# A change to a kernel

A Trainium2 kernel in Tile for eight cores. Each change is traced through the code before it is run; then its result is given, and at the end why.

## The inputs

From the reference program:

~~~python
D_MODEL = 1024
BATCH = 1
SEQ = 512
DEPTH = 2
D_MIX = D_MODEL
SSD_WIDTH = D_MIX // 2
SSD_HEADDIM = 64
SSD_HEADS = SSD_WIDTH // SSD_HEADDIM
SSD_GROUPS = 2
SSD_HEADS_PER_GROUP = SSD_HEADS // SSD_GROUPS
SSD_STATE = 128
SSD_XBC = SSD_WIDTH + 2 * SSD_GROUPS * SSD_STATE
CONV_WIDTH = 4
CHUNK = 128
ATTN_WIDTH = D_MIX - SSD_WIDTH
DIFF_HEAD_DIM = 64
DIFF_HEADS = ATTN_WIDTH // (2 * DIFF_HEAD_DIM)
DIFF_V_DIM = 2 * DIFF_HEAD_DIM
ATTN_QK = DIFF_HEADS * 2 * DIFF_HEAD_DIM
ATTN_V = DIFF_HEADS * DIFF_V_DIM
Q_BLOCK = 128
ROPE_THETA = 10000.0
D_FF = -(-(8 * D_MODEL) // (3 * 256)) * 256
IN_SPLITS = (SSD_WIDTH, SSD_XBC, SSD_HEADS, ATTN_QK, ATTN_QK, ATTN_V)
D_IN_PROJ = SSD_WIDTH + SSD_XBC + SSD_HEADS + 2 * ATTN_QK + ATTN_V
ALPHA = (2 * DEPTH) ** 0.25
BETA = (8 * DEPTH) ** -0.25
N_MOD = 6
EPS = 1e-5
kernel_name = 'hymba_ssd_diffattn_deepnorm_adaln'
_drawn_inputs = setup_float32
def setup_float32(seed: int = 0) -> dict:
    key = jax.random.key(0)
    ks = jax.random.split(key, 22)
    f32 = jnp.float32
    L = DEPTH
    def nrm(k, shape, scale):
        return jax.random.normal(k, shape, f32) * scale
    x = nrm(ks[0], (BATCH, SEQ, D_MODEL), 1.0)
    c = nrm(ks[1], (BATCH, D_MODEL), 1.0)
    w_mod = nrm(ks[2], (L, D_MODEL, N_MOD * D_MODEL), 0.01)
    b_mod = nrm(ks[3], (L, N_MOD * D_MODEL), 0.01)
    w_in = nrm(ks[4], (L, D_MODEL, D_IN_PROJ), D_MODEL ** -0.5)
    conv_w = nrm(ks[5], (L, CONV_WIDTH, SSD_XBC), CONV_WIDTH ** -0.5)
    conv_b = nrm(ks[6], (L, SSD_XBC), 0.02)
    dt0 = jnp.exp(jax.random.uniform(ks[7], (L, SSD_HEADS), f32, math.log(1e-3), math.log(1e-1)))
    dt_bias = dt0 + jnp.log(-jnp.expm1(-dt0))
    a_log = jnp.log(jax.random.uniform(ks[8], (L, SSD_HEADS), f32, 1.0, 16.0))
    d_skip = 1.0 + nrm(ks[9], (L, SSD_HEADS), 0.02)
    ssd_norm_w = 1.0 + nrm(ks[10], (L, SSD_WIDTH), 0.02)
    lam_qk = nrm(ks[11], (L, 4, DIFF_HEAD_DIM), 0.1)
    attn_norm_w = 1.0 + nrm(ks[12], (L, DIFF_V_DIM), 0.02)
    w_out = nrm(ks[13], (L, D_MIX, D_MODEL), BETA * D_MIX ** -0.5)
    ln1_g = 1.0 + nrm(ks[14], (L, D_MODEL), 0.02)
    ln1_b = nrm(ks[15], (L, D_MODEL), 0.02)
    w_gate_up = nrm(ks[16], (L, D_MODEL, 2 * D_FF), D_MODEL ** -0.5)
    w_down = nrm(ks[17], (L, D_FF, D_MODEL), BETA * D_FF ** -0.5)
    ln2_g = 1.0 + nrm(ks[18], (L, D_MODEL), 0.02)
    ln2_b = nrm(ks[19], (L, D_MODEL), 0.02)
    return {'x': x, 'c': c, 'w_mod': w_mod, 'b_mod': b_mod, 'w_in': w_in,
            'conv_w': conv_w, 'conv_b': conv_b, 'dt_bias': dt_bias, 'a_log': a_log,
            'd_skip': d_skip, 'ssd_norm_w': ssd_norm_w, 'lam_qk': lam_qk,
            'attn_norm_w': attn_norm_w, 'w_out': w_out, 'ln1_g': ln1_g, 'ln1_b': ln1_b,
            'w_gate_up': w_gate_up, 'w_down': w_down, 'ln2_g': ln2_g, 'ln2_b': ln2_b}
def setup_float32(seed=0):
    import zlib
    import numpy as np
    out = dict(_drawn_inputs(seed))
    spreads = {}
    factors = {'b_mod': 3.553, 'conv_b': 5.262, 'd_skip': 8.0, 'ssd_norm_w': 8.0, 'attn_norm_w': 8.0}
    for name, (base, spread) in spreads.items():
        noise = np.random.default_rng([zlib.crc32(name.encode()), seed]).standard_normal(out[name].shape)
        drawn = base * np.exp(spread * noise) if base else spread * noise
        out[name] = __import__('jax').numpy.asarray(drawn.astype(out[name].dtype))
    for name, factor in factors.items():
        out[name] = (out[name] * factor).astype(out[name].dtype)
    return out
def setup_inputs():
    return {k: jnp.asarray(v).astype(jnp.bfloat16) for k, v in setup_float32(0).items()}
~~~

## The kernel

This version passes the check below. Parts that the changes do not touch are left out, as marked.

~~~python
import math
import numpy as np
import ml_dtypes
from concourse import mybir
import concourse.bass as bass
BF = mybir.dt.bfloat16
F32 = mybir.dt.float32
A = mybir.AluOpType
AF = mybir.ActivationFunctionType
AX = mybir.AxisListType
CH = [0, 3, 1, 2]
CK = [0, 1, 3, 2]
# ... lines 13 to 20 left out
def _consts():
# ... lines 22 to 36 left out
    cbf = np.concatenate([nmask, rot, cos, sin, es, tri, -tri], 1).astype(ml_dtypes.bfloat16)
# ... lines 38 to 64 left out
    return (ident.astype(ml_dtypes.bfloat16), cbf, cf, chalf.astype(ml_dtypes.bfloat16), cj)
def kernel(tc, ins, outs):
# ... lines 67 to 70 left out
    cbf_d = nc.inline_tensor(cbf_np, name="cbf_d")
    cf_d = nc.inline_tensor(cf_np, name="cf_d")
    ch_d = nc.inline_tensor(ch_np, name="ch_d")
    cj_d = nc.inline_tensor(cj_np, name="cj_d")
    ps_ = nc.sync.partition_id()
# ... lines 76 to 80 left out
    with tc.sbuf_pool(name="cst", bufs=1) as cst, tc.sbuf_pool(name="wts", bufs=1) as wts, \
            tc.sbuf_pool(name="xch", bufs=1) as xch, tc.sbuf_pool(name="wk", bufs=1) as wk, \
            tc.psum_pool(name="ps", bufs=8) as psp, tc.manual_schedule(engines={mybir.EngineType.Activation, mybir.EngineType.DVE, mybir.EngineType.PE, mybir.EngineType.Pool, mybir.EngineType.SP}):
        def bank(name, dt=F32):
            return psp.tile([128, 512 if dt == F32 else 1024], dt, name=name, tag="b")
# ... lines 86 to 94 left out
        xa = cst.tile([128, 4, 1024], BF, name="xa")
# ... lines 96 to 102 left out
        def wload(o, i, depth=0):
            d = nc.sync.dma_start(out=o, in_=i)
            if gate:
                tc.add_manual_dep(d.ins, gate.pop().ins.name, SYNC, reason="gate")
            if depth and len(chain) >= depth:
                tc.add_manual_dep(d.ins, chain[-depth].ins.name, SYNC, reason="pace")
            chain.append(d)
        def load_wm(l, piece, depth=0):
            lo, n = (0, 256) if piece == 0 else (2048, 512)
            t = wts.tile([128, 8, n], BF, name=f"wm{l}{piece}", tag=f"wm{piece}")
            src = ins["w_mod"][l].rearrange("(t p) d -> p t d", p=128)[:, :, lo:lo + 8 * n][:, :, bass.ds(ps_ * n, n)]
            k = 2 if piece == 0 else 4
            for i in range(k):
                w = 8 // k
                wload(t[:, i * w:(i + 1) * w], src[:, i * w:(i + 1) * w], depth)
            wm[l, piece] = t
        load_wm(0, 0)
        for t in range(2):
            wload(xa[:, t], ins["x"][0, t * 128:(t + 1) * 128, :])
        nc.gpsimd.dma_start(out=pkA[0:64, :], in_=ins["conv_w"].rearrange("l k (r p) -> (l k r) p", p=128))
        nc.gpsimd.dma_start(out=pkA[64:80, :], in_=ins["conv_b"].rearrange("l (r p) -> (l r) p", p=128))
        nc.gpsimd.dma_start(out=pkA[80:88, :], in_=ins["ssd_norm_w"].rearrange("l (r p) -> (l r) p", p=128))
        nc.gpsimd.dma_start(out=pkA[88:90, :], in_=ins["attn_norm_w"][:, :])
        hv = cst.tile([128, 3, 2, 4], BF, name="hv")
        def load_hv(i, nm):
            nc.gpsimd.dma_start(out=hv[:, i], in_=ins[nm].rearrange("l (g e) -> g l e", g=2)[bass.ds(pg_ // 4, 1)].squeeze(0).partition_broadcast(128))
        cjf = cst.tile([128, 81], F32, name="cjf")
        load_hv(0, "dt_bias")
        nc.gpsimd.dma_start(out=cjf[:], in_=cj_d[bass.ds(pg_ % 4, 1)].squeeze(0))
        trif_ = cst.tile([128, 128], F32, name="trif")
        trif = trif_[:]
        cf = cst.tile([128, 256], F32, name="cf")
        pairm, identa = cf[:, 0:128], cf[:, 128:256]
        cbf = cst.tile([128, 1664], BF, name="cbf")
        nmask, rotm = cbf[:, 0:128], cbf[:, 128:256]
        cosT, sinT = cbf[:, 256:768], cbf[:, 768:1280]
        esum = cbf[:, 1280:1408].rearrange("p (j c) -> p j c", j=2)
        trib, ntrib = cbf[:, 1408:1536], cbf[:, 1536:1664]
        chf = cst.tile([128, 1280], BF, name="chf")
        lamt = cst.tile([128, 2, 4, 64], BF, name="lamt")
        win = {}
        def load_bc(l, ws, depth=0):
            src = ins["w_in"][l].rearrange("(t p) d -> p t d", p=128)
            for i in range(2):
                for u in range(2):
                    wload(ws[:, 4 * u:4 * u + 4, 256 + 128 * i:384 + 128 * i],
                          src[:, 4 * u:4 * u + 4, 1024 + 256 * i:1280 + 256 * i][:, :, bass.ds((ps_ // 4) * 128, 128)], depth)
        def load_win(l, depth=0):
            src = ins["w_in"][l].rearrange("(t p) d -> p t d", p=128)
            g = ps_ // 4
            h = ps_ // 2
            ws = wts.tile([128, 8, 772], BF, name=f"ws{l}", tag="ws")
            wa = wts.tile([128, 8, 384], BF, name=f"wa{l}", tag="wa")
            def part(o, i):
                for u in range(2):
# ... lines 158 to 165 stand in the diff
            if l == 0:
                load_bc(l, ws)
            if l == 0:
# ... lines 169 to 179 stand in the diff
        def load_v(l):
            full = ins["w_in"][l].rearrange("(t p) d -> p t d", p=128)
            src = full[:, :, 1544 + 1024:1544 + 1536]
            for u in range(2):
                wload(win[l][0][:, 4 * u:4 * u + 4, 512:768], full[:, 4 * u:4 * u + 4, 0:512][:, :, bass.ds((ps_ // 4) * 256, 256)])
            for u in range(2):
                wload(win[l][1][:, 4 * u:4 * u + 4, 256:384], src[:, 4 * u:4 * u + 4, bass.ds((ps_ // 2) * 128, 128)])
        wo, wgu, wdn = {}, {}, {}
        def load_wo(l):
            t = wts.tile([128, 8, 1024], BF, name=f"wo{l}", tag="wo")
            src = ins["w_out"][l].rearrange("(t p) d -> p t d", p=128)
            for i in range(8):
                wload(t[:, i], src[:, i], 3)
            wo[l] = t
        def load_ffn(l, lo=0, hi=8):
            if lo == 0:
                wgu[l] = wts.tile([128, 8, 1408], BF, name=f"wgu{l}", tag="wgu")
            t = wgu[l]
            src = ins["w_gate_up"][l].rearrange("(t p) d -> p t d", p=128)
            for s in range(lo, hi):
                k = SL[s]
                wload(t[:, k, 0:704], src[:, k, 0:2816][:, bass.ds((ps_ % 4) * 704, 704)], 4)
                wload(t[:, k, 768:1408], src[:, k, 2816:5568][:, bass.ds((ps_ % 4) * 704, 640)], 4)
            if hi == 8:
                wload(t[:, :, 704:768], src[:, :, 3456:5632][:, :, bass.ds((ps_ % 4) * 704, 64)], 4)
        def load_dn(l):
            d = wts.tile([128, 6, 1024], BF, name=f"wdn{l}", tag="wdn")
            src = ins["w_down"][l].rearrange("(s r) d -> s r d", s=4)[bass.ds(ps_ % 4, 1)].squeeze(0)
            for i in range(6):
                n = 128 if i < 5 else 64
                wload(d[0:n, i], src[i * 128:i * 128 + n], 5)
            wdn[l] = d
        lnr = {}
        rows = {}
        for nm in ["ln1_g", "ln1_b", "ln2_g", "ln2_b"]:
            rows[nm] = cst.tile([128, 2, 512], BF, name=nm)
            for l in range(2):
                lnr[nm, l] = rows[nm][:, l]
        def load_rows(names):
            for nm in names:
                for h in range(2):
                    wload(rows[nm][h * 64:(h + 1) * 64], ins[nm][:, h * 512:(h + 1) * 512].partition_broadcast(64), 6)
        moda0 = xch.tile([128, 8, 2], F32, name="moda0")
        modx = xch.tile([128, 8, 4], F32, name="modx")
        modb1 = xch.tile([128, 8, 6], F32, name="modb1")
        hrA = xch.tile([128, 8, 8, 64], BF, name="hrA")
        hrB = xch.tile([128, 8, 8, 64], BF, name="hrB")
        strc = xch.tile([128, 8, 256], BF, name="strc")
        atrc = xch.tile([128, 8, 4], F32, name="atrc")
# ... lines 229 to 233 left out
        with tc.collective(replica_groups=G8, shared_outs=shared, sems=30) as cc:
# ... lines 235 to 254 left out
            nc.vector.tensor_copy(bmo[:, :, 0:2], cC[:, :, 0:16][:, :, bass.ds(pv_ * 2, 2)])
            nc.vector.tensor_copy(bmo[:, :, 2:6], cC[:, :, 16:48][:, :, bass.ds(pv_ * 4, 4)])
# ... lines 257 to 270 left out
            def mod_add(l, piece, pm, dst):
                n, o = (2, 0) if piece == 0 else (4, 2)
                nc.vector.tensor_tensor(dst, pm[:, 0:n * MW:MW], bmo[:, l, o:o + n], A.add)
            def mod_piece(l, piece, dst):
                mod_add(l, piece, mod_mm(l, piece), dst)
            def warm(n, N=512, rhs=None):
                if n:
                    w = bank(f"warm{len(warmed)}")
                    warmed.append(w)
                    for _ in range(n):
                        nc.tensor.matmul(w[:, 0:N], lhsT=ident, rhs=(cbf[:, 0:N] if rhs is None else rhs), start=True, stop=True)
            warmed = []
            def transposes(c):
                j = CH.index(c)
                for s in range(8):
                    nc.tensor.transpose(ptxs[s][:, j * 128:(j + 1) * 128], xa[:, c, SL[s] * 128:(SL[s] + 1) * 128], ident)
# ... lines 287 to 289 left out
            gate.append(nc.vector.tensor_tensor(mm0[:], pm_[:, 0:2 * MW:MW], bmo[:, 0, 0:2], A.add))
            for t in range(2, 4):
                wload(xa[:, t], ins["x"][0, t * 128:(t + 1) * 128, :])
            colA = pack(pkA, "A")
            tok0 = bstart(moda0[:], mm0[:], "R p f -> S p R f")
            load_hv(1, "a_log")
            load_hv(2, "d_skip")
            for i, nm in enumerate(["ln1_g", "ln1_b", "ln2_g", "ln2_b"]):
                nc.gpsimd.dma_start(out=pkB[16 * i:16 * i + 16, :], in_=ins[nm].rearrange("l (r p) -> (l r) p", p=128))
            load_win(0)
            wload(cf[:], cf_d[:, 128:384])
            load_wm(0, 1, 4)
            bwait(tok0)
            anw = [cst.tile([128, 1], F32, name=f"anw{ll}") for ll in range(2)]
            der = [dict(), dict()]
            for l in range(2):
                der[l]["dg"] = cst.tile([128, 4, 5, 128], BF, name=f"dg{l}", tag="dg") if l == 0 else None
                der[l]["li"] = 0.8 - 0.6 * math.exp(-0.3 * l)
            cwo = cst.tile([128, 2, 4, 4], F32, name="cwo")
            cbo = cst.tile([128, 2, 4], F32, name="cbo")
            snw = cst.tile([128, 2, 2], F32, name="snw")
            sel = cst.tile([128, 4, 64], BF, name="sel")
            def conv_diags(l, lo=0, hi=4, eng=nc.vector):
                if l:
                    der[l]["dg"] = cst.tile([128, 4, 5, 128], BF, name="dg1", tag="dg")
                for ct in range(lo, hi):
                    for k in range(4):
                        eng.tensor_scalar(der[l]["dg"][:, ct, k], ident, cwo[:, l, k, ct:ct + 1], None, A.mult)
                    eng.tensor_scalar(der[l]["dg"][:, ct, 4], ident, cbo[:, l, ct:ct + 1], None, A.mult)
            def own_sel():
                nc.gpsimd.memset(sel[:], 0.0)
                for j in range(4):
                    nc.gpsimd.tensor_copy(sel[:, j, 16 * j:16 * j + 16], ident[:, bass.ds(pg_ * 16, 16)])
            def own_columns():
                cA = colA[:, 0:64].rearrange("p (l k r) -> p l k r", l=2, k=4)
                cB = colA[:, 64:80].rearrange("p (l r) -> p l r", l=2)
                gv = pv_ // 4
                nc.vector.tensor_scalar(cwo[:, :, :, 0:2], cA[:, :, :, 0:4][:, :, :, bass.ds(gv * 2, 2)], 0.5, None, A.mult)
                nc.vector.tensor_scalar(cwo[:, :, :, 2:3], cA[:, :, :, 4:6][:, :, :, bass.ds(gv, 1)], 0.5, None, A.mult)
                nc.vector.tensor_scalar(cwo[:, :, :, 3:4], cA[:, :, :, 6:8][:, :, :, bass.ds(gv, 1)], 0.5, None, A.mult)
                nc.vector.tensor_scalar(cbo[:, :, 0:2], cB[:, :, 0:4][:, :, bass.ds(gv * 2, 2)], 0.5, None, A.mult)
                nc.vector.tensor_scalar(cbo[:, :, 2:3], cB[:, :, 4:6][:, :, bass.ds(gv, 1)], 0.5, None, A.mult)
                nc.vector.tensor_scalar(cbo[:, :, 3:4], cB[:, :, 6:8][:, :, bass.ds(gv, 1)], 0.5, None, A.mult)
                nc.vector.tensor_copy(snw[:], colA[:, 80:88].rearrange("p (l r) -> p l r", l=2)[:, :, bass.ds(gv * 2, 2)])
                for ll in range(2):
                    nc.vector.tensor_scalar(anw[ll][:], colA[:, 88 + ll:89 + ll], 1.0 - der[ll]["li"], None, A.mult)
            own_columns()
            ah = cst.tile([128, 8], F32, name="ah")
            conv_diags(0, 0, 2)
            own_sel()
            conv_diags(0, 2, 4, nc.gpsimd)
            s1 = cst.tile([128, 8], F32, name="s1")
            m0 = moda0[:].rearrange("p r f -> p (r f)")
# ... lines 343 to 349 stand in the diff
                dst = hrA[:, s].rearrange("p r (q j) -> p j (r q)", j=4)
                src = pt[:, 0:512].rearrange("p (j n) -> p j n", j=4)
                t = SL[s]
                if s % 2 == 0:
                    nc.scalar.activation(dst, src, AF.Identity, scale=s1[:, t:t + 1], bias=m0[:, t:t + 1])
                else:
                    nc.vector.tensor_scalar(dst, src, s1[:, t:t + 1], m0[:, t:t + 1], A.mult, A.add)
            nlam, colB, xal_, tokm = [], [], [], []
            def mixer(l, hr):
                d = der[l]
                ws, wa = win[l]
                hj = hr[:].rearrange("p t r (q j) -> p t j (r q)", j=4)
                hk = hr[:].rearrange("p t r (q a b) -> p t b a (r q)", a=2, b=2)
                pkq = {}
                def kproj(lo, hi):
                    if "k" not in pkq:
                        pkq["k"] = bank(f"pk{l}")
                    for s in range(lo, hi):
                        nc.tensor.matmul(pkq["k"][:], lhsT=wa[:, SL[s], 128:256], rhs=hk[:, s], start=(s == 0), stop=(s == 7))
                def qproj(lo, hi):
                    if "q" not in pkq:
# ... lines 371 to 380 stand in the diff
                    nc.vector.tensor_copy(hs[:, uu, 3:131], hj[:, uu, bass.ds(pv_ % 4, 1)].squeeze(2))
                    after = nc.vector.tensor_scalar(hs[:, uu, 0:3], hj[:, uu, bass.ds(((pv_ % 4) * 2 + 1) % 5 % 4, 1), 125:128].squeeze(2), cjf[:, 80:81], None, A.mult)
                if l == 1:
                    wo_gain(1)
                    gate.append(after)
                    load_v(1)
                    load_wo(1)
                pdt = bank(f"pdt{l}")
                for s in range(8):
                    nc.tensor.matmul(pdt[:, 0:4], lhsT=hs[:, s, 3:131], rhs=ws[:, SL[s], 768:772], start=(s == 0), stop=(s == 7))
                dtx = wk.tile([128, 4], F32, name=f"dtx{l}", tag="dtx")
                nc.vector.tensor_tensor(dtx[:], pdt[:, 0:4], hv[:, 0, l], A.add)
                dt = wk.tile([128, 4], F32, name=f"dt{l}", tag="dt")
                nc.scalar.activation(dt[:], dtx[:], AF.Softplus)
                if l == 0:
                    nc.scalar.activation(ah[:], hv[:, 1].rearrange("p l e -> p (l e)"), AF.Exp)
# ... lines 397 to 404 stand in the diff
                    for u in range(2):
                        ct = 2 * hp + u
                        for s in range(8):
                            nc.tensor.matmul(px[:, u * 131:(u + 1) * 131], lhsT=ws[:, SL[s], ct * 128:(ct + 1) * 128], rhs=hs[:, s], start=(s == 0), stop=(s == 7))
                    nc.vector.tensor_copy(xr[:, 2 * hp:2 * hp + 2, :], px[:, 0:262].rearrange("p (u n) -> p u n", u=2))
                    if hp == 1 - l:
                        nav = wk.tile([128, 4], F32, name=f"nav{l}", tag="nav")
                        nc.vector.tensor_tensor(nav[:], dt[:], ah[:, 4 * l:4 * l + 4], A.mult)
                        av = wk.tile([128, 4], F32, name=f"av{l}", tag="av")
                        nc.vector.tensor_scalar(av[:], nav[:], -1.0, None, A.mult)
                        avb = wk.tile([128, 2, 4], BF, name=f"avb{l}", tag="avb")
                        nc.vector.tensor_copy(avb[:, 0], av[:])
# ... lines 417 to 424 stand in the diff
                    return tz, pz
                def ztanh():
                    nc.scalar.activation(tz[:], pz[:, 0:256], AF.Tanh, scale=0.5)
                def conv(hp):
                    pcv = bank(f"pcv{l}{hp}")
                    for u in range(2):
                        for k in range(4):
                            nc.tensor.matmul(pcv[:, u * 128:(u + 1) * 128], lhsT=d["dg"][:, 2 * hp + u, k], rhs=xr[:, 2 * hp + u, k:k + 128], start=(k == 0), stop=False)
                        nc.tensor.matmul(pcv[:, u * 128:(u + 1) * 128], lhsT=d["dg"][:, 2 * hp + u, 4], rhs=onesb[:], start=False, stop=True)
                    tv = wk.tile([128, 256], F32, name=f"tv{l}{hp}", tag="tv", bufs=2)
                    nc.scalar.activation(tv[:], pcv[:, 0:256], AF.Tanh)
                    nc.vector.scalar_tensor_tensor(xc[:, 2 * hp:2 * hp + 2].rearrange("p u n -> p (u n)"), tv[:], 1.0, pcv[:, 0:256], A.add, A.mult)
                pv = []
                def vproj(lo, hi):
                    if not pv:
                        pv.append(bank(f"pv{l}"))
                    for j in range(lo, hi):
                        for s in range(8):
                            nc.tensor.matmul(pv[0][:, j * 128:(j + 1) * 128], lhsT=hj[:, s, JK[j]], rhs=wa[:, SL[s], 256:384], start=(s == 0), stop=(s == 7))
                rot = {}
                def keys():
                    t1 = wk.tile([128, 512], BF, name=f"rt1{l}", tag="rt1")
                    nc.gpsimd.tensor_tensor(t1[:], kr[:], cosT, A.mult)
                    prk = bank(f"prk{l}")
                    nc.tensor.matmul(prk[:], lhsT=rotm, rhs=kr[:], start=True, stop=True)
                    rot["k"] = t1, prk
                def keys2():
                    t1, prk = rot["k"]
                    t2 = wk.tile([128, 512], BF, name=f"rt2{l}", tag="rt2")
                    nc.vector.tensor_tensor(t2[:], prk[:], sinT, A.mult)
                    return t2
                def keys3(t2):
                    kT = wk.tile([128, 512], BF, name=f"kT{l}", tag="kT")
                    nc.vector.tensor_tensor(kT[:], rot["k"][0][:], t2[:], A.add)
                    return kT
                def queries1():
                    qf = wk.tile([128, 256], BF, name=f"qr{l}", tag="qr")
                    nc.scalar.activation(qf[:], pkq["q"][:, 0:256], AF.Copy, scale=0.125)
                    q1 = wk.tile([128, 256], BF, name=f"rq1{l}", tag="rq1")
                    nc.gpsimd.tensor_tensor(q1[:], qf[:], chf[:, 768:1024], A.mult)
                    rot["q"] = q1, qf
                def queries():
                    q1, qf = rot["q"]
                    prq = bank(f"prq{l}")
                    nc.tensor.matmul(prq[:, 0:256], lhsT=rotm, rhs=qf[:], start=True, stop=True)
                    rot["q"] = q1, prq
                def queries2():
                    q1, prq = rot["q"]
                    q2 = wk.tile([128, 256], BF, name=f"rq2{l}", tag="rq2")
                    nc.vector.tensor_tensor(q2[:], prq[:, 0:256], chf[:, 1024:1280], A.mult)
                    qT = wk.tile([128, 256], BF, name=f"qT{l}", tag="qT")
                    nc.vector.tensor_tensor(qT[:], q1[:], q2[:], A.add)
# ... lines 477 to 484 left out
                    for e in range(4):
                        for i in range(2):
                            nc.tensor.matmul(rot["d"][:, e * 128:(e + 1) * 128], lhsT=avb[:, i, e:e + 1].to_broadcast([128, 128]), rhs=trib, start=False, stop=(e == 3 and i == 1))
                cse = wk.tile([128, 8], F32, name=f"cse{l}", tag="cse")
                att = wk.tile([128, 4], F32, name=f"att{l}", tag="att")
                ee = wk.tile([128, 8], F32, name=f"ee{l}", tag="ee")
                dtd = wk.tile([128, 4], F32, name=f"dtd{l}", tag="dtd")
                toks = {}
                def sums_of_steps():
                    pcs = bank(f"pcs{l}")
                    nc.tensor.matmul(pcs[:, 0:4], lhsT=trif, rhs=av[:], start=True, stop=True)
                    nc.tensor.matmul(pcs[:, 4:8], lhsT=onesf[:], rhs=av[:], start=True, stop=True)
                    nc.vector.tensor_copy(att[:], pcs[:, 4:8])
                    nc.vector.tensor_copy(cse[:, 0:4], pcs[:, 0:4])
                    toks["at"] = bstart(atrc[:], att[:], "R p f -> S p R f")
                    nc.vector.tensor_tensor(cse[:, 4:8], att[:], cse[:, 0:4], A.subtract)
                def exps_of_steps():
                    nc.scalar.activation(ee[:], cse[:], AF.Exp)
                    nc.vector.tensor_tensor(dtd[:], dt[:], ee[:, 4:8], A.mult)
                xt = wk.tile([128, 3, 128], BF, name=f"xt{l}", tag="xt")
                xs4 = xt[:, 0:2].rearrange("p i (u n) -> p (i u) n", u=2)
                def token_major():
                    ptx = bank(f"ptxs{l}", BF)
                    for i in range(3):
                        nc.tensor.transpose(ptx[:, i * 128:(i + 1) * 128], xc[:, i], ident)
                    nc.vector.tensor_copy(xt[:], ptx[:, 0:384].rearrange("p (i n) -> p i n", i=3))
                xdd = wk.tile([128, 4, 64], BF, name=f"xdd{l}", tag="xdd")
                smsg = wk.tile([128, 256], BF, name=f"smsg{l}", tag="smsg")
                xdt = wk.tile([128, 4, 64], BF, name=f"xdt{l}", tag="xdt")
                skp = wk.tile([128, 4, 64], BF, name=f"skp{l}", tag="skp")
                def state_in():
                    nc.vector.tensor_tensor(xdd[:], xs4, dtd[:].unsqueeze(2).to_broadcast([128, 4, 64]), A.mult)
                def state_out():
                    pst = bank(f"pst{l}")
                    nc.tensor.matmul(pst[:, 0:256], lhsT=xt[:, 2], rhs=xdd[:].rearrange("p e n -> p (e n)"), start=True, stop=True)
                    sm_ = nc.scalar.copy(smsg[:], pst[:, 0:256])
                    toks["st"] = bstart(strc[:], smsg[:], "R p f -> S p R f")
                    gate.append(sm_)
                    if l == 0:
                        load_wo(0)
                    load_ffn(l, 0, 7 if l == 0 else 5)
                def products():
                    nc.gpsimd.tensor_tensor(xdt[:], xs4, dt[:].unsqueeze(2).to_broadcast([128, 4, 64]), A.mult)
                    nc.gpsimd.tensor_tensor(skp[:], xs4, hv[:, 2, l].unsqueeze(2).to_broadcast([128, 4, 64]), A.mult)
                cbm = wk.tile([128, 128], BF, name=f"cbm{l}", tag="cbm")
                def inner():
                    pcb = bank(f"pcb{l}")
                    nc.tensor.matmul(pcb[:, 0:128], lhsT=xc[:, 2], rhs=xc[:, 3], start=True, stop=True)
                    nc.scalar.copy(cbm[:], pcb[:, 0:128])
                if l == 0:
# ... lines 535 to 560 stand in the diff
                    sums_of_steps()
                    t2 = keys2()
                    conv(0)
                    exps_of_steps()
                    conv(1)
                    kT = keys3(t2)
                    qproj(4, 8)
                    queries1()
                    tz, pz = zproj()
                    queries()
                    ztanh()
                    token_major()
                    inner()
                    decay1()
                    products()
                    state_in()
                    state_out()
                    decay2()
                    qT = queries2()
                pcr = rot["d"]
                bwait(toks["at"])
                nmx = wk.tile([128, 4], F32, name=f"nmx{l}", tag="nmx")
                sums = wk.tile([128, 4], F32, name=f"sums{l}", tag="sums")
                sps = []
                pr = {}
                for b in range(2):
                    banks = [bank(f"sp{l}{b * 2 + m}") for m in range(2)]
                    sps += banks
                    o = 0 if b == 0 else 256
                    for lo in range(0, o + 256, 256):
                        if lo == o:
                            for m in range(2):
                                nc.tensor.matmul(banks[m][:, o:o + 256], lhsT=ident, rhs=chf[:, 2 * o:2 * o + 256], start=True, stop=False)
# ... lines 594 to 599 stand in the diff
                def top(u):
                    nc.vector.tensor_reduce(nmx[:, u:u + 1], sps[u][:, 0:256 if u < 2 else 512], AX.X, A.max, negate=True)
                at = atrc[:].rearrange("p (g j) f -> p g j f", g=2)[:, bass.ds(pv_ // 4, 1)].squeeze(1)
                nc.vector.tensor_tensor(lt[:], cjf[:, 0:64].rearrange("p (a e b) -> p a e b", a=4, e=4),
                                        at.rearrange("p b e -> p e b").unsqueeze(1).to_broadcast([128, 4, 4, 4]), A.mult)
                nc.vector.tensor_reduce(lw[:], lt[:].rearrange("p a e b -> p (a e) b"), AX.X, A.add)
                nc.vector.tensor_tensor(lw[:], lw[:], cjf[:, 64:80], A.add)
                top(0)
                top(1)
                top(2)
# ... lines 610 to 616 stand in the diff
                    nc.scalar.activation(pt[:, 0:nk], sps[u][:, 0:nk], AF.Exp, bias=nmx[:, u:u + 1], accum_out=sums[:, u:u + 1])
# ... lines 618 to 626 stand in the diff
                nc.gpsimd.tensor_tensor(sze[:], sz[:].rearrange("p (e n) -> p e n", e=4), ee[:, 0:4].unsqueeze(2).to_broadcast([128, 4, 64]), A.mult)
                bwait(toks["st"])
                vproj(0, 4)
                rc = wk.tile([128, 4], F32, name=f"rc{l}", tag="rc")
                dgw = wk.tile([128, 4, 128], BF, name=f"dgw{l}", tag="dgw")
                wT = wk.tile([128, 6, 128], BF, name=f"wT{l}", tag="wT")
                po = bank(f"po{l}")
                def diag(b):
                    nc.vector.reciprocal(rc[:, 2 * b:2 * b + 2], sums[:, 2 * b:2 * b + 2])
                    nc.vector.tensor_scalar(dgw[:, 2 * b], ident, rc[:, 2 * b:2 * b + 1], None, A.mult)
                    nc.vector.tensor_scalar(dgw[:, 2 * b + 1], ident, rc[:, 2 * b + 1:2 * b + 2], nlam[l][:, 0:1], A.mult, A.mult)
                def comb(b):
                    nkb = 2 if b == 0 else 4
                    o = 0 if b == 0 else 2
                    pwt = bank(f"pwt{l}{b}")
                    for i in range(nkb):
                        for m in range(2):
                            nc.tensor.matmul(pwt[:, i * 128:(i + 1) * 128], lhsT=pr[2 * b + m][:, i * 128:(i + 1) * 128], rhs=dgw[:, 2 * b + m], start=(m == 0), stop=(m == 1))
                    nc.scalar.copy(wT[:, o:o + nkb], pwt[:, 0:nkb * 128].rearrange("p (i n) -> p i n", i=nkb))
                def pov(b):
                    nkb = 2 if b == 0 else 4
                    o = 0 if b == 0 else 2
                    for i in range(nkb):
                        nc.tensor.matmul(po[:, b * 128:(b + 1) * 128], lhsT=wT[:, o + i], rhs=vs[:, i], start=(i == 0), stop=(i == nkb - 1))
                diag(0)
                comb(0)
                vs = wk.tile([128, 4, 128], BF, name=f"vs{l}", tag="vs")
                nc.scalar.copy(vs[:], pv[0][:].rearrange("p (j v) -> p j v", j=4))
                own = strc[:].rearrange("p (g j) f -> p g j f", g=2)[:, bass.ds(pv_ // 4, 1)].squeeze(1)
                owg = strc[:].rearrange("p (g j) f -> p g j f", g=2)[:, bass.ds(pg_ // 4, 1)].squeeze(1)
                wst = wk.tile([128, 3, 4, 64], BF, name=f"wst{l}", tag="wst")
                wsg = wk.tile([128, 1, 4, 64], BF, name=f"wsg{l}", tag="wsg")
                mt = wk.tile([128, 4, 128], BF, name=f"mt{l}", tag="mt")
                nc.gpsimd.tensor_tensor(wsg[:].rearrange("p j e n -> p (j e) n"), owg[:, 3:4].rearrange("p j (e n) -> p (j e) n", e=4),
                                        we[:, 12:16].unsqueeze(2).to_broadcast([128, 4, 64]), A.mult)
                nc.gpsimd.tensor_tensor(mt[:], lm[:], cbm[:].unsqueeze(1).to_broadcast([128, 4, 128]), A.mult)
                diag(1)
                nc.vector.tensor_tensor(wst[:].rearrange("p j e n -> p (j e) n"), own[:, 0:3].rearrange("p j (e n) -> p (j e) n", e=4),
                                        we[:, 0:12].unsqueeze(2).to_broadcast([128, 12, 64]), A.mult)
                comb(1)
                pov(0)
                pyo = bank(f"pyo{l}")
                for j in range(4):
                    src = wst[:, j] if j < 3 else wsg[:, 0]
                    nc.tensor.matmul(pyo[:, 0:256], lhsT=xc[:, 3], rhs=src.rearrange("p e n -> p (e n)"), start=(j == 0), stop=(j == 3))
                pov(1)
                pyd = bank(f"pyd{l}")
                for e in range(4):
                    nc.tensor.matmul(pyd[:, e * 64:(e + 1) * 64], lhsT=mt[:, e], rhs=xdt[:, e], start=True, stop=False)
# ... lines 676 to 683 left out
                nc.vector.tensor_tensor(szd[:], pyd[:, 0:256], sz[:], A.mult)
# ... lines 685 to 688 left out
                nc.vector.tensor_scalar(ss[:], ss[:], 1.0 / 128, EPS, A.mult, A.add)
                nc.vector.tensor_tensor(yg[:, 0:256], yo[:], szd[:], A.add)
                if l == 0:
                    pxl = own_tokens()
                else:
                    warm(6)
# ... lines 695 to 704 left out
                on = wk.tile([128, 2, 128], BF, name=f"on{l}", tag="on")
# ... lines 706 to 709 left out
                if l == 1:
                    warm(2)
# ... lines 712 to 719 left out
                warm(4 if l == 0 else 3)
# ... lines 721 to 765 left out
            def own_tokens():
                pxl = bank("pxl")
                for j in range(4):
                    for h2 in range(2):
                        nc.tensor.matmul(pxl[h2 * 64:(h2 + 1) * 64, :], lhsT=sel[:, j], rhs=xa[:, CH[j], h2 * 512:(h2 + 1) * 512], start=(j == 0), stop=(j == 3))
# ... lines 771 to 773 left out
            def lambda_sums():
                for ll in range(2):
                    lp = wk.tile([128, 2, 64], F32, name=f"lpr{ll}", tag="lpr", bufs=2)
                    nc.vector.tensor_tensor(lp[:], lamt[:, ll, 0:4:2], lamt[:, ll, 1:4:2], A.mult)
                    nc.vector.tensor_reduce(lsm[:, ll], lp[:], AX.X, A.add)
            def lambdas():
                for ll in range(2):
                    nl = cst.tile([128, 1], F32, name=f"nlam{ll}")
                    nc.vector.tensor_tensor(nl[:], lex[:, ll, 1:2], lex[:, ll, 0:1], A.subtract)
                    nc.vector.tensor_scalar(nl[:], nl[:], -der[ll]["li"], None, A.add)
# ... lines 784 to 804 left out
            def derive1b(l):
# ... lines 806 to 810 left out
                eng.tensor_scalar(f24(a2[:]), mvec(l, 2), 1.0, None, A.add)
                eng.tensor_tensor(ab[:, 0:8], a2[:], colB[0][:, 8 * l:8 + 8 * l], A.mult)
                eng.tensor_tensor(b2[:], colB[0][:, 16 + 8 * l:24 + 8 * l], a2[:], A.mult)
                eng.tensor_tensor(f24(ab[:, 8:16]), f24(b2[:]), mvec(l, 1), A.add)
                d["ab"] = ab
            def gain(l):
# ... lines 817 to 819 left out
                nc.vector.tensor_scalar(G[:], pg[:], 1.0, None, A.add)
# ... lines 821 to 832 left out
            def wo_gain(l):
# ... lines 834 to 839 left out
                nc.vector.tensor_scalar(GW[:], pg[:].rearrange("p (h c) -> p h c", h=2), 1.0, None, A.add)
# ... lines 841 to 845 left out
            def derive2(l):
# ... lines 847 to 850 left out
                for h in range(2):
# ... lines 852 to 854 left out
                    nc.vector.tensor_scalar(G2[:, h * 512:(h + 1) * 512], pg[:], 1.0, None, A.add)
                d["G2"] = G2
            def row_sums(name, step, mid=None):
# ... lines 858 to 872 left out
                nc.vector.tensor_tensor(sts[:, 0:1], st0[:], st1[:], A.add)
                nc.vector.tensor_scalar(sts[:, 1:2], st0[:], st1[:, 0:1], -1.0, A.add, A.mult)
                return r, sts, qs
            def gated_sum(name, pw, G, xal, mid=None, plain=False):
                t = wk.tile([128, 512], F32, name=f"nt{name}", tag="rn")
                def step(u, c, r, acc):
                    if u == 1 and plain:
                        nc.vector.scalar_tensor_tensor(r, xal[:, c], ALPHA, pw[u][:, 0:256], A.mult, A.add, accum_out=acc)
                        return
                    nc.vector.tensor_tensor(t[:, c], pw[u][:, 0:256], G[:, c], A.mult)
                    nc.vector.scalar_tensor_tensor(r, xal[:, c], ALPHA, t[:, c], A.mult, A.add, accum_out=acc)
                return row_sums(name, step, mid)
            def joined_sum(name, pr, xal):
                def step(u, c, r, acc):
                    nc.vector.scalar_tensor_tensor(r, xal[:, c], ALPHA, pr[u][:, 0:256], A.mult, A.add, accum_out=acc)
                return row_sums(name, step)
            def norm1(name, rsq, warmth=0):
                r, sts, qs = rsq
                pp = bank(f"npp{name}")
                warm(warmth)
# ... lines 893 to 895 left out
            def norm2(name, pp, warmth=0):
                warm(warmth)
                mv = wk.tile([128, 4], F32, name=f"nmv{name}", tag="nmv", bufs=2)
                nc.vector.tensor_scalar(mv[:, 1:2], pp[:, 0:1], pp[:, 1:2], pp[:, 2:3], A.mult, A.add)
# ... lines 900 to 904 left out
            def send_h(name, r, mv, rstd, av, bv, dst):
# ... lines 906 to 916 left out
                warm(8 if name == "a0" else 6)
                for x in range(2):
                    dd = hsd[:, 4 * x:4 * x + 4].rearrange("p s (q j) -> p s j q", j=4)
                    for s in range(4):
# ... lines 921 to 924 left out
                        else:
                            last[0] = nc.vector.tensor_scalar(dd[:, s], src, av[:, t:t + 1], bv[:, t:t + 1], A.mult, A.add)
# ... lines 927 to 929 left out
            def send_rows(name, r, mv, rstd, rows, dst):
# ... lines 931 to 943 left out
                warm(8 if name == "a0" else 6)
# ... lines 945 to 955 left out
            def derive3():
# ... lines 957 to 960 left out
                nc.vector.tensor_scalar(a13, ma[:, 4:8], 1.0, None, A.add)
                nc.vector.tensor_tensor(b1[:], colB[0][:, 48:56], a1[:], A.mult)
                nc.vector.tensor_tensor(b13, b13, ma[:, 0:4], A.add)
                nc.vector.tensor_tensor(a1[:], a1[:], colB[0][:, 32:40], A.mult)
                ab1[0] = (a1, b1)
            def residual(name, r, mv, rstd, g, b):
# ... lines 967 to 970 left out
                nc.gpsimd.tensor_tensor(xn[:], n[:], b, A.add)
                return xn
            def ffn(l, hr, xal):
# ... lines 974 to 977 left out
                def mm(i, lo, hi):
                    for u in range(2):
                        if (i, u) not in bk:
                            bk[i, u] = bank(f"f{l}{i}{u}")
                        for s in range(lo, hi):
                            nc.tensor.matmul(bk[i, u][:, 0:256], lhsT=wg[:, SL[s], 768 * u + i * 128:768 * u + (i + 1) * 128],
                                             rhs=hb[:, s, bass.ds(pe_ // 4, 1)].squeeze(1), start=(s == 0), stop=(s == 7))
# ... lines 985 to 999 left out
                for s in range(8):
                    nc.tensor.matmul(bt[:, 0:256], lhsT=wg[:, SL[s], 640:768],
                                         rhs=hb[:, s, bass.ds(pe_ // 4, 1)].squeeze(1), start=(s == 0), stop=(s == 7))
# ... lines 1003 to 1031 left out
                if l == 0:
# ... lines 1033 to 1037 left out
                    for j in range(2):
                        gather(j, pr, j == 1, j == 0)
                        warm(2 - 2 * j)
# ... lines 1041 to 1052 left out
                nc.vector.scalar_tensor_tensor(fo[0][:], n[0][:], sa[1][:, 0:1], lnr["ln2_b", 1], A.mult, A.add)
# ... lines 1054 to 1057 left out
                nc.vector.scalar_tensor_tensor(fo[1][:], n[1][:], sb[1][:, 0:1], lnr["ln2_b", 1], A.mult, A.add)
# ... lines 1059 to 1118 left out
~~~

## The check

Each version is built for the chip and then run in the instruction-level simulator with its race detector on. The run must end, and the outputs must be finite and agree with the reference within bounds. A version can fail by a data race, a semaphore race, a deadlock, NaN or inf, wrong values, a read of memory that it has not written, or a refusal by the build. The simulator fills memory that was never written with NaN and refuses most reads of bytes that still belong to an earlier tile. Tile gives a tile its slot at its first write; tiles of one tag take their slots in the order in which the code first writes them, while other ready work may be reordered; a deadlock over slots is found when the kernel is built.

## Change 1, to the kernel above

~~~diff
--- before.py
+++ after.py
@@ -158,8 +158,8 @@
                     wload(o[:, 4 * u:4 * u + 4], i[:, 4 * u:4 * u + 4], depth)
             def att(i):
                 part(wa[:, :, i * 128:(i + 1) * 128], src[:, :, 1544 + 512 * i:1544 + 512 * (i + 1)][:, :, bass.ds(h * 128, 128)])
+            att(1)
             if l == 1:
-                att(1)
                 att(0)
             wload(ws[:, :, 768:772], src[:, :, 1536:1544][:, :, bass.ds(g * 4, 4)], depth)
             part(ws[:, :, 0:256], src[:, :, 512:1024][:, :, bass.ds(g * 256, 256)])
@@ -169,11 +169,10 @@
                 wload(trif, cf_d[:, 0:128])
                 wload(lamt[:], ins["lam_qk"][:].partition_broadcast(128))
             if l == 0:
+                wload(cbf[:], cbf_d[:])
+                att(0)
+                wload(chf[:], ch_d[bass.ds(ps_ % 2, 1)].squeeze(0))
                 part(ws[:, :, 512:768], src[:, :, 0:512][:, :, bass.ds(g * 256, 256)])
-                att(1)
-                att(0)
-                wload(cbf[:], cbf_d[:])
-                wload(chf[:], ch_d[bass.ds(ps_ % 2, 1)].squeeze(0))
             if l == 0:
                 att(2)
             win[l] = (ws, wa)
@@ -343,7 +342,7 @@
             ptxs = [bank(f"ptx{s}", BF) for s in range(8)]
             for c in range(4):
                 transposes(c)
-            warm(8, 512, xa[:, 0, 0:512])
+            warm(5, 512, xa[:, 0, 0:512])
             nc.vector.tensor_scalar(s1[:], m0[:, 8:16], 1.0, None, A.add)
             for s in range(8):
                 pt = ptxs[s]
@@ -371,10 +370,10 @@
                         pkq["q"] = bank(f"pq{l}")
                     for s in range(lo, hi):
                         nc.tensor.matmul(pkq["q"][:, 0:256], lhsT=wa[:, SL[s], 0:128], rhs=hj[:, s, bass.ds((pe_ % 2) * 2, 2)], start=(s == 0), stop=(s == 7))
+                kproj(0, 4)
                 if l == 1:
-                    kproj(0, 4)
                     qproj(0, 4)
-                    kproj(4, 8)
+                kproj(4, 8)
                 hs = wk.tile([128, 8, 131], BF, name=f"hs{l}", tag="hs")
                 for u in range(2):
                     uu = slice(4 * u, 4 * u + 4)
@@ -397,8 +396,7 @@
                 else:
                     nc.scalar.activation(dumx[:], ones1[:], AF.Exp)
                 kr = wk.tile([128, 512], BF, name=f"kr{l}", tag="kr")
-                if l == 1:
-                    nc.vector.tensor_copy(kr[:], pkq["k"][:])
+                nc.vector.tensor_copy(kr[:], pkq["k"][:])
                 xr = wk.tile([128, 4, 131], BF, name=f"xr{l}", tag="xr")
                 for hp in range(2):
                     px = bank(f"px{l}{hp}")
@@ -417,8 +415,8 @@
                         nc.vector.tensor_tensor(avb[:, 1], av[:], avb[:, 0], A.subtract)
                 sz = wk.tile([128, 256], F32, name=f"sz{l}", tag="sz")
                 xc = wk.tile([128, 4, 128], BF, name=f"xc{l}", tag="xc")
-                def zproj():
-                    pz = bank(f"pz{l}")
+                def zproj(pz=None):
+                    pz = pz or bank(f"pz{l}")
                     for s in range(8):
                         nc.tensor.matmul(pz[:, 0:256], lhsT=hs[:, s, 3:131], rhs=ws[:, SL[s], 512:768], start=(s == 0), stop=(s == 7))
                     tz = wk.tile([128, 256], F32, name=f"tz{l}", tag="tv", bufs=2)
@@ -535,26 +533,23 @@
                     conv(0)
                     conv(1)
                     sums_of_steps()
-                    tz, pz = zproj()
-                    ztanh()
                     exps_of_steps()
+                    keys()
                     token_major()
+                    t2 = keys2()
                     products()
                     state_in()
-                    kproj(0, 8)
-                    nc.vector.tensor_copy(kr[:], pkq["k"][:])
                     lambda_sums()
+                    kT = keys3(t2)
                     state_out()
                     qproj(0, 8)
-                    keys()
                     queries1()
                     queries()
                     nc.scalar.activation(lex[:], lsm[:], AF.Exp)
+                    pz = bank(f"pz{l}")
                     inner()
-                    t2 = keys2()
                     decay1()
                     decay2()
-                    kT = keys3(t2)
                     qT = queries2()
                 else:
                     keys()
@@ -594,6 +589,8 @@
                         for m in range(2):
                             p = slice(64 * m, 64 * m + 64)
                             nc.tensor.matmul(banks[m][:, lo:lo + 256], lhsT=qT[p, b * 128:(b + 1) * 128], rhs=kT[p, lo:lo + 256], start=(lo != o), stop=True)
+                if l == 0:
+                    tz, pz = zproj(pz)
                 lt = wk.tile([128, 4, 4, 4], F32, name=f"lt{l}", tag="lt")
                 lw = wk.tile([128, 16], F32, name=f"lw{l}", tag="lw")
                 we = wk.tile([128, 16], BF, name=f"we{l}", tag="we")
@@ -610,7 +607,6 @@
                 top(3)
                 if l == 0:
                     lambdas()
-                nc.vector.scalar_tensor_tensor(sz[:], tz[:], 1.0, pz[:, 0:256], A.add, A.mult)
                 def expo(u):
                     nk = 256 if u < 2 else 512
                     pt = wk.tile([128, 512], BF, name=f"pp{l}{u}", tag=f"pp{u}")
@@ -618,9 +614,12 @@
                     pr[u] = pt
                 expo(0)
                 expo(1)
+                if l == 0:
+                    ztanh()
                 expo(2)
                 nc.scalar.activation(we[:], lw[:], AF.Exp)
                 expo(3)
+                nc.vector.scalar_tensor_tensor(sz[:], tz[:], 1.0, pz[:, 0:256], A.add, A.mult)
                 lm = wk.tile([128, 4, 128], BF, name=f"lm{l}", tag="lm")
                 nc.scalar.activation(lm[:], pcr[:].rearrange("p (e n) -> p e n", e=4), AF.Exp)
                 sze = wk.tile([128, 4, 64], F32, name=f"sze{l}", tag="sze")
~~~

### Trace

1. The hunks, in order.
 - `load_win`: `att(1)` is hoisted for both layers. For l=0, `cbf`, `att(0)` and `chf` now load ahead of `ws[:, :, 512:768]`. Tiles touched: `ws`, `wa`, `cbf`, `chf`.
 - `warm(8, ...)` becomes `warm(5, ...)`: one bank of tag "b".
 - `kproj(0, 4)` and `kproj(4, 8)` now run at the head of the mixer in layer 0 too: bank `pk0`, weights `wa[..., 128:256]`.
 - The `kr` copy is unconditional at its early place.
 - `zproj` takes an optional bank.
 - The l=0 branch is reordered: `keys`, `keys2`, `keys3` and `lambda_sums` move up, `zproj` and `ztanh` leave, and `pz = bank(...)` is made before `inner()`.
 - `zproj(pz)` runs after the score matmuls in layer 0.
 - The `sz` operation moves below `expo(3)`, and `ztanh()` goes between `expo(1)` and `expo(2)`. Tags: "tv" (bufs=2) and "b" (bufs=8).

2. Loads: is any column of layer 0 lost or loaded twice? `att(1)` fills `wa[128:256]`, `att(0)` fills `0:128`, `att(2)` fills `256:384`. `ws` gets `0:256` and `512:768` by `part`, `256:512` by `load_bc`, and `768:772` by `wload`. `cbf`, `chf`, `trif` and `lamt` each load once. For l=1 the order is `att(1)`, `att(0)`, as before, and `load_v(1)` still supplies the rest. `att` and `part` are defined before the hoisted call. All bytes are covered.

3. Does the reordering disturb `gate` or `chain`? The entry appended with `mm0` is popped by the first `wload` of `xa[:, 2]`, ahead of `load_win(0)`. The pacing of `load_wm(0, 1, 4)` names `chain[-4]`, always an earlier DMA. Depths in layer 0's `load_win` are 0. A DMA can therefore wait only on earlier instructions here. Closed.

4. `warm(5, 512, xa[:, 0, 0:512])` writes a ninth bank after `ptx0..ptx7`. It waits until one `ptx` is read by the `hrA` writes on ACT or DVE. Those need `s1` and `m0`, not the warm matmuls. The loop count has no reader. Closed.

5. Early keys. `kproj(0, 4)` writes `pk0` with `start=(s == 0)` at s=0, adds s=1..3, then `kproj(4, 8)` adds s=4..7 with `stop=(s == 7)`. The `qproj` between the halves exists only for l=1 and has its own bank, so one group does not clear another's written-bits. The Trainium skill's PSUM page states that a first matmul clears a whole bank in the quadrants it writes, so separate banks are what matters. `hk` reads `hrA`, filled before the mixer; `wa[128:256]` comes from `att(1)`.

6. Is the `kr` copy ordered and complete? It reads `pkq["k"]`, which now exists for l=0 since `kproj` filled the key in `pkq`. DVE reads PSUM and writes bf16 to SBUF, which is legal. The old second copy in the l=0 branch is removed, so there is one writer. Readers are `t1` on Pool and `prk` on PE in `keys()`, both later, and Tile inserts the waits.

7. The new l=0 branch, by producer. `keys()` uses `cosT` and `rotm` from `cbf`, loaded. `keys2` reads `prk` with `sinT`: one PSUM input. `keys3` adds `t1` and `t2`, both SBUF. `t2` is bound before `keys3(t2)`, and `kT` before the scores. `token_major` needs `xc` from both `conv` calls. `products` and `state_in` need `xt`, `dt`, `dtd`; `exps_of_steps` precedes them. `lambda_sums` fills `lsm` before the `lex` exponential, and `lambdas()` reads `lex` later. `qproj(0, 8)` precedes `queries1`, `queries`, `queries2`. No name is read before its assignment.

8. Can the in-order engines cross there? PE: `keys` matmul, `token_major`, `state_out`, `qproj`, `queries`, `inner`, decay. DVE: `xt` copy, `t2`, `xdd`, lambda sums, `kT`. Pool: `t1`, then `products`, then `q1`. `kT` waits on `t1`, which waits on `kr`, copied earlier on DVE. `state_out` on PE waits on `xdd`, ahead of `kT` on DVE. `queries1` on ACT follows the `smsg` copy and waits on `qproj`, which follows `pst`. Every wait points back in program order.

9. The name `pz`. `zproj(pz=None)` has its own local; `pz or bank(...)` keeps the passed tile, unless the tile class defines a false truth value, which no printed line shows. For l=1, `zproj()` makes its own bank. `ztanh` reads `tz` and `pz` of the mixer, bound by `tz, pz = zproj(pz)` before the call in layer 0 and by `tz, pz = zproj()` in layer 1. The handle made before `inner()` has no slot until its first write.

10. Could a PSUM slot be missing when `pz0` is first written, after `sp00..sp03`? At that point `rot["d"]` (read by `lm` after `expo(3)`) and four score banks are live, plus `pz0`: six. `pq0`, `prq0`, `pcb0`, `pst0` and `prk0` have readers `queries1`, `queries2`, `inner`, `state_out` and `keys2`, all earlier in the streams. Before the change `pz0` was also held across the scores, so the set was the same six. `pv0` makes seven and `pwt00` eight only if none has been freed; `sp00` goes after `expo(0)`. Were slots handed out in strict rotation, the eighth tile after `rot["d"]` would be `pwt01`, in `comb(1)`, past `lm`. No wait for a slot depends on a later instruction of the same engine.

11. ACT now holds `ztanh` between `expo(1)` and `expo(2)`. It waits on `zproj`, which PE issues after the scores and before `vproj`. `zproj` needs `hs` and `ws[512:768]`, both ready, and no exponential once a bank is free. `tz0` is the third "tv" tile, after `tv00` and `tv01`; `tv00` was read by DVE in `conv(0)`. `sz` on DVE then waits on `ztanh`; `expo(0)` and `expo(1)` need only `top(0)` and `top(1)`, ahead of `sz`; `expo(2)` and `expo(3)` likewise need `top(2)`, `top(3)`. No loop.

12. The `sz` move: between its old and new place only ACT operations are written (`expo`, `ztanh`, `we`), so DVE's order is unchanged in both layers. Its readers, `sze` on Pool and `szd` on DVE, come afterwards. It has one PSUM input, `pz`.

13. Weight reuse: `ws0` is now read later, by `zproj`. Does the single-slot `ws1` load block something `zproj` needs? The call to `load_win(1)` is in lines left out. It writes `wa1` first, which waits for `vproj(0, 4)` on `wa0`, and PE issues that after `zproj`; so the later read adds no wait beyond the one present. `hs` is replaced only in mixer 1.

14. Exchanges: `toks["at"]` and `toks["st"]` are started in `sums_of_steps` and `state_out`, neither of which needs `zproj`. So moving `zproj` past `bwait(toks["at"])` makes no cycle between cores. The arithmetic is unchanged.

15. Weighing: no fault found. The riskiest new access is the late write of `pz0` with `ztanh` in the middle of the exponentials; it closes on `tz, pz = zproj(pz)` standing before `expo(0)` with six banks live out of eight. The remaining doubt is the truth value of a tile and the omitted lines. The forecast is a pass.

Verdict before the run: it passes the check (chance of passing: 88 in 100).

### Result

The version passed the check.

## Why change 1 passed

A near version read memory that it had not written, or went out of bounds:

~~~text
concourse.bass_interp.WorkerFailure: Worker process crashed during simulation: 3 (exit code 1), 5 (exit code 1), 7 (exit code 1), 8 (exit code 1)
Worker 3 raised RuntimeError: Attempt to read data for sbuf tensor tz0_579 (id: 93) accessed memory that's potentially conflicting with
- tv00_442 (line 432, id: 78)
(The other workers' errors are in this exception's `raised`, and on stderr.)
~~~

From that version to this one:

~~~diff
--- before.py
+++ after.py
@@ -608,5 +608,4 @@
                 if l == 0:
                     lambdas()
-                nc.vector.scalar_tensor_tensor(sz[:], tz[:], 1.0, pz[:, 0:256], A.add, A.mult)
                 def expo(u):
                     nk = 256 if u < 2 else 512
@@ -621,4 +620,5 @@
                 nc.scalar.activation(we[:], lw[:], AF.Exp)
                 expo(3)
+                nc.vector.scalar_tensor_tensor(sz[:], tz[:], 1.0, pz[:, 0:256], A.add, A.mult)
                 lm = wk.tile([128, 4, 128], BF, name=f"lm{l}", tag="lm")
                 nc.scalar.activation(lm[:], pcr[:].rearrange("p (e n) -> p e n", e=4), AF.Exp)
~~~

The place that could most easily break is the read of `tz` by DVE. In layer 0 change 1 takes `ztanh()`, the only writer of `tz`, out of the branch and calls it between `expo(1)` and `expo(2)`. `zproj(pz)` only creates the tile and fills `pz`.

The `sz` operation, `nc.vector.scalar_tensor_tensor(sz[:], tz[:], ...)`, must therefore be written after that call. Here it stands after `expo(3)`, so its read follows the write in code order and Tile makes DVE wait for ACT.

The near version left the same line before `def expo(u)`, ahead of `ztanh()`. The read then had no earlier write to wait for. `tz0` is the third tile of tag "tv" with `bufs=2`, after `tv00` and `tv01`. The message names `tz0_579` as read and `tv00_442` as the conflicting tile, which fits `tz0` being placed on `tv00`'s slot. The simulator refuses most reads of bytes that still belong to an earlier tile.

What decides is code order: in straight code Tile makes a read wait only for writes that stand before it in the code. The bytes read were not yet those of `tz0`, because `ztanh()`, its only writer, had not run when DVE read them. Layer 1 was safe in both versions, because its branch calls `ztanh()` right after `queries()`, before the `sz` line. What the near version would do on a chip is not run.

The trace in hindsight. The forecast was right. No step that the result turns on is false, but two details are off. Step 1 lists `lambda_sums` among the calls that move up, while in the diff it is an unchanged line that stays between `state_in()` and `state_out()`. Step 2 says that `load_v(1)` supplies the rest of layer 1, but it fills only `ws[:, :, 512:768]` and `wa[:, :, 256:384]`; `ws[:, :, 256:512]` is filled by `load_bc`, whose call for layer 1 is not in the printed lines. The deciding step is 11: "`sz` on DVE then waits on `ztanh`", with `tz0` recounted as the third "tv" tile after `tv00` and `tv01`.

Step 12 treats the move of `sz` as neutral because DVE's order is unchanged. That is true, and it names `ztanh` among the operations passed, but it does not say that `ztanh()` is the writer of `tz`, so that passing it is what keeps layer 0 right. Step 15 accordingly names `zproj(pz)` and the bank count as the closing facts, not the place of `sz`.

The pass shows that neither the doubt in step 9 about `pz or bank(...)` nor the slots of step 10 did harm in this check. It does not show the truth value of a tile, since `zproj` returns the bank that it used and the caller rebinds `pz` to it either way. Steps 10 and 13 leaned in part on left-out lines.

To carry over. When a deferred helper that writes a tile is moved later, check that every reader of that tile is written after the new call in each layer's branch, since creating the tile does not write it.
